# A change to a kernel

A Trainium2 kernel in Tile. Each change is traced through the code before it is run; then its result is given, and at the end why.

## The inputs

From the reference program:

~~~python
D_MODEL = 1024
BATCH = 1
SEQ = 256
DEPTH = 2
GDN_HEADS = 8
GDN_DK = 128
GDN_DV = 128
GDN_QK = GDN_HEADS * GDN_DK
GDN_WIDTH = GDN_HEADS * GDN_DV
GDN_CONV_CH = 2 * GDN_QK + GDN_WIDTH
CONV_WIDTH = 5
CHUNK = 64
DIFF_HEADS = 8
DIFF_DH = 64
DIFF_DV = 2 * DIFF_DH
DIFF_QK = DIFF_HEADS * 2 * DIFF_DH
DIFF_WIDTH = DIFF_HEADS * DIFF_DV
Q_BLOCK = 128
ROPE_THETA = 500000.0
ROPE_DIM = DIFF_DH // 4
EPS = 1e-6
_SEG = (GDN_QK, GDN_QK, GDN_WIDTH, 4 * GDN_HEADS, GDN_WIDTH,
        DIFF_QK, DIFF_QK, DIFF_WIDTH, DIFF_WIDTH, D_MODEL, D_MODEL)
N_IN = sum(_SEG)
SPLIT_IDX = tuple(sum(_SEG[:i + 1]) for i in range(len(_SEG) - 1))
kernel_name = "hybrid_gdn_diffattn_gated_merge_encoder"
_drawn_inputs = setup_inputs
def setup_inputs(seed: int = 0) -> dict:
    key = jax.random.key(seed)
    ks = jax.random.split(key, 16)
    f32 = jnp.float32
    x = jax.random.normal(ks[0], (BATCH, SEQ, D_MODEL), f32)
    positions = (jnp.arange(SEQ, dtype=jnp.int32)[None, :]
                 + jax.random.randint(ks[1], (BATCH, 1), 0, 4096, dtype=jnp.int32))
    norm_w = 1.0 + 0.02 * jax.random.normal(ks[2], (DEPTH, D_MODEL), f32)
    w_in = jax.random.normal(ks[3], (DEPTH, D_MODEL, N_IN), f32) * D_MODEL ** -0.5
    conv_w = jax.random.normal(ks[4], (DEPTH, CONV_WIDTH, GDN_CONV_CH), f32) * CONV_WIDTH ** -0.5
    a_log = jnp.log(jax.random.uniform(ks[5], (DEPTH, 2, GDN_HEADS), f32, 1.0, 16.0))
    dt = jnp.exp(jax.random.uniform(ks[6], (DEPTH, 2, GDN_HEADS), f32, math.log(1e-3), math.log(1e-1)))
    dt_bias = dt + jnp.log(-jnp.expm1(-dt))
    gdn_norm_w = 1.0 + 0.02 * jax.random.normal(ks[7], (DEPTH, GDN_DV), f32)
    diff_lambda = 0.1 * jax.random.normal(ks[8], (DEPTH, 4, DIFF_DH), f32)
    diff_subln_w = 1.0 + 0.02 * jax.random.normal(ks[9], (DEPTH, DIFF_DV), f32)
    w_pa = jax.random.normal(ks[10], (DEPTH, GDN_WIDTH, D_MODEL), f32) * GDN_WIDTH ** -0.5
    w_pb = jax.random.normal(ks[11], (DEPTH, DIFF_WIDTH, D_MODEL), f32) * DIFF_WIDTH ** -0.5
    w_out = jax.random.normal(ks[12], (DEPTH, D_MODEL, D_MODEL), f32) * D_MODEL ** -0.5
    final_norm_w = 1.0 + 0.02 * jax.random.normal(ks[13], (D_MODEL,), f32)
    return {"x": x, "positions": positions, "norm_w": norm_w, "w_in": w_in, "conv_w": conv_w,
            "a_log": a_log, "dt_bias": dt_bias, "gdn_norm_w": gdn_norm_w,
            "diff_lambda": diff_lambda, "diff_subln_w": diff_subln_w, "w_pa": w_pa,
            "w_pb": w_pb, "w_out": w_out, "final_norm_w": final_norm_w}
def setup_inputs(seed=0):
    import zlib
    import numpy as np
    out = dict(_drawn_inputs(seed))
    spreads = {}
    factors = {'norm_w': 2.785,
     'gdn_norm_w': 6.407,
     'diff_lambda': 3.625,
     'diff_subln_w': 8.0,
     'final_norm_w': 2.739}
    for name, (base, spread) in spreads.items():
        noise = np.random.default_rng([zlib.crc32(name.encode()), seed]).standard_normal(out[name].shape)
        drawn = base * np.exp(spread * noise) if base else spread * noise
        out[name] = __import__('jax').numpy.asarray(drawn.astype(out[name].dtype))
    for name, factor in factors.items():
        out[name] = (out[name] * factor).astype(out[name].dtype)
    return out
~~~

## The kernel

This version passes the check below. Parts that the changes do not touch are left out, as marked.

~~~python
import math
from contextlib import ExitStack, nullcontext
import concourse.bass as bass
import concourse.tile as tile
from concourse import mybir
from concourse._compat import with_exitstack
F32 = mybir.dt.float32
F32R = mybir.dt.float32r
I32 = mybir.dt.int32
AF = mybir.ActivationFunctionType
ALU = mybir.AluOpType
AX = mybir.AxisListType
PSUM = bass.MemoryType.PSUM
DRAM = bass.MemoryType.DRAM
P = 128
DM = 1024
KT = DM // P
SEQ = 256
NM = SEQ // P
DEPTH = 2
NH = 8
TAPS = 5
DH = 64
RD = 8
EPS = 1e-6
HP = None
WARM = 1
BIG = -1.0e30
INV_FREQ = [
# ... lines 30 to 38 left out
TWO_PI_A = 6.28125
TWO_PI_B = 1.93500518798828125e-3
TWO_PI_C = 2.0 * math.pi - TWO_PI_A - TWO_PI_B
C_QA, C_KA, C_VA, C_AB, C_ZA = 0, 1024, 2048, 3072, 3104
C_QB, C_KB, C_VB, C_ZB, C_GA, C_GB = 4128, 5152, 6176, 7200, 8224, 9248
# ... lines 44 to 62 left out
):
    nc = tc.nc
    V, S, G, T = nc.vector, nc.scalar, nc.gpsimd, nc.tensor
    def pool(name, bufs=1, space=None):
        kw = {} if space is None else {"space": space}
        return ctx.enter_context(tc.tile_pool(name=name, bufs=bufs, **kw))
    const = pool("const")
    wpool = pool("wpool")
    big = pool("big")
    work = pool("work", 2)
# ... lines 73 to 77 left out
    def bank(name):
        return ps_m.tile([P, 512], F32, tag="m", name=name)
    def banks2(name):
        return [ps_p.tile([P, 512], F32, tag="p", name=f"{name}{i}") for i in range(2)]
    def bank_c(name):
        return ps_c.tile([P, 512], F32, tag="c", name=name)
    def mid(ap, n):
        return ap.unsqueeze(1).to_broadcast([ap.shape[0], n] + list(ap.shape[1:]))
    def last(ap, n):
        return ap.unsqueeze(ap.ndim).to_broadcast(list(ap.shape) + [n])
    mark = {}
    ident = const.tile([P, P], F32, name="ident")
    tri = const.tile([P, 2, P], F32, name="tri")
# ... lines 91 to 93 left out
    id2 = const.tile([64, 32], F32, name="id2")
# ... lines 95 to 99 left out
    mhalf = const.tile([P, 16], F32, name="mhalf")
    phalf = const.tile([P, 16], F32, name="phalf")
    G.memset(mhalf, -0.5)
    G.memset(phalf, 0.5)
    pos_i = const.tile([P, NM], I32, name="pos_i")
    with nc.allow_non_contiguous_dma(reason="one position per partition"):
        G.dma_start(out=pos_i, in_=positions.rearrange("o (m p) -> p (o m)", p=P))
    def e4(name, tag):
        return [big.tile([P, NM, 512], F32, tag=tag, name=f"{name}_{i}", bufs=2) for i in range(2)]
    def heads4(ap):
        return ap.rearrange("p (h e) -> p h e", e=P)
    def rsqrt_rows(dst, src, scale, n, power=None):
        pre = small.tile([P, 16], F32, tag="rspre", name="rspre")
        G.tensor_scalar(pre[:, :n], src, scale, EPS, ALU.mult, ALU.add)
        mark["pow"] = G.tensor_tensor(dst, pre[:, :n], (power or mhalf)[:, :n], ALU.pow).ins
    def norm_row(w_row, nm):
        row = work.tile([P, DM], F32, tag="w4c", name=f"wr_{nm}", bufs=3)
        nc.scalar.dma_start(out=row[0:1, :], in_=w_row.unsqueeze(0))
        wb = [bank(f"wb_{nm}{i}") for i in range(2)]
        for i in range(2):
            T.matmul(wb[i], tri[0:1, 0, :], row[0:1, 512 * i : 512 * i + 512], start=True, stop=True)
        return wb
    def norm_weights(w_row, nm):
        wb = work.tile([P, DM], F32, tag="w4c", name=f"wb_{nm}", bufs=3)
        nc.sync.dma_start(out=wb, in_=w_row.partition_broadcast(P))
        return [wb[:, :512], wb[:, 512:]]
    def norm_tiles(nm, m):
        return (work.tile([P, DM], F32, tag="w4c", name=f"h_{nm}{m}", bufs=3),
                small.tile([P, 1], F32, tag="xr", name=f"xr_{nm}{m}"),
                small.tile([P, 2], F32, tag="xss", name=f"xss_{nm}{m}"))
    def norm_factor(xt_, m, h, r, ss, halves_):
        for i in halves_:
            sq = S.activation(h[:, 512 * i : 512 * i + 512], xt_[i][:, m, :], AF.Square,
                              accum_out=ss[:, i : i + 1]).ins
        V.tensor_tensor(r, ss[:, 0:1], ss[:, 1:2], ALU.add)
        rsqrt_rows(r, r, 1.0 / DM, 1)
        return sq
    def normed(xt_, wb, m, nm, after=None):
        h, r, ss = norm_tiles(nm, m)
        sq = norm_factor(xt_, m, h, r, ss, range(2))
        for i in range(2):
            cs = slice(512 * i, 512 * i + 512)
            with behind(after):
                hh = V.scalar_tensor_tensor(h[:, cs], xt_[i][:, m, :], r, wb[i],
                                            ALU.mult, ALU.mult).ins
        mark["norm", m] = sq, hh
        return h
    def split_T(dst, src, m, nm, bank=bank, w=None):
        pt = bank(f"pt_{nm}{m}")
        for j in range(4):
            tr = T.transpose(pt[:, j * P : (j + 1) * P], src[:, j, :], ident).ins
        mark["turn"] = tr
        ptv = pt.rearrange("p (j t) -> p j t", j=4)
        hi = dst[:, 0, :, m * P : (m + 1) * P]
        lo = dst[:, 1, :, m * P : (m + 1) * P]
        if w is None:
            a_ = S.copy(hi, ptv).ins
            mark["split"] = a_, V.tensor_tensor(lo, ptv, hi.bitcast(F32), ALU.subtract).ins
        else:
            S.activation(hi, ptv, AF.Copy, scale=w)
            V.scalar_tensor_tensor(lo, ptv, w, hi.bitcast(F32), ALU.mult, ALU.subtract)
    def pair(nm):
        return [big.tile([P, 2, 4, SEQ], F32R, tag="p8", name=f"{nm}_{i}", bufs=4) for i in range(2)]
    def behind(ins):
        return nullcontext() if ins is None else tc.issue_after(ins)
    def weights(w, c0, n, nm, homes=(None,) * 4, ahead=True, later=None, spare=()):
        for kp in range(4):
            act, dve = (later or {}).get(kp, (None, None))
            with tc.high_priority(offset=HP) if ahead and homes[kp] is None else nullcontext():
                if homes[kp] is not None:
                    hi, lo = homes[kp][:, 0], homes[kp][:, 1]
                else:
                    hi = wpool.tile([P, 2, 512], F32R, tag="hi", name=f"hi_{nm}{kp}", bufs=2)
                    lo = wpool.tile([P, 2, 512], F32R, tag="lo", name=f"lo_{nm}{kp}", bufs=2)
                if kp in spare:
                    raw = work.tile([P, 2, 512], F32, tag="w4a", name=f"raw_{nm}{kp}", bufs=2)
                else:
                    raw = wpool.tile([P, 2, 512], F32, tag="raw", name=f"raw_{nm}{kp}", bufs=3)
                nc.sync.dma_start(
                    out=raw[:, :, :n],
                    in_=w[kp * 256 : (kp + 1) * 256, c0 : c0 + n].rearrange("(k p) c -> p k c", p=P))
                with behind(act):
                    S.copy(hi[:, :, :n], raw[:, :, :n])
                with behind(dve):
                    V.tensor_tensor(lo[:, :, :n], raw[:, :, :n], hi[:, :, :n].bitcast(F32),
                                    ALU.subtract)
            for k in range(2):
                yield 2 * kp + k, hi[:, k, :n], lo[:, k, :n]
    def proj_tm(act, w, c0, n, evac, nm, places=(None,) * 4):
        accs = banks2(f"pp_{nm}")
        for kt, hi, lo in weights(w, c0, n, nm, places):
            for m in range(NM):
                ts_ = slice(m * P, (m + 1) * P)
                o = accs[m][:, :n]
                T.matmul(o, act[kt // 4][:, 0, kt % 4, ts_], hi, start=kt == 0, stop=False)
                T.matmul(o, act[kt // 4][:, 0, kt % 4, ts_], lo, start=False, stop=False)
                mark["proj"] = T.matmul(o, act[kt // 4][:, 1, kt % 4, ts_], hi, start=False,
                                        stop=kt == KT - 1).ins
        for m in range(NM):
            evac(m, accs[m][:, :n])
    def homes(tags, nm):
        for tag, n in tags:
            t_ = big.tile([P, n, 2, 2, 512], F32R, tag=tag, name=f"w{tag}_{nm}")
            for k in range(n):
                yield t_[:, k]
    def proj_by_tile(act, w, c0, evac, nm, places, later=None, turn=None, spare=(), between=None):
        accs = banks2(f"pp_{nm}")
        ws = []
        parts = weights(w, c0, 512, nm, places, ahead=False, later=later, spare=spare)
        if between is None:
            ws.extend(parts)
        for m in range(NM):
            ts_ = slice(m * P, (m + 1) * P)
            o = accs[m]
            for kt in range(KT):
                if len(ws) == kt:
                    if kt == 2:
                        between()
                    ws.append(next(parts))
                hi, lo = ws[kt][1:]
                if kt == 6 and turn and turn(m):
                    mark["proj"] = turn(m)
                ah, al = (act[kt // 4][:, part, kt % 4, ts_] for part in range(2))
                for a_, w_ in ((ah, hi), (ah, lo), (al, hi)):
                    with behind(mark.get("proj")):
                        mark["proj"] = T.matmul(o, a_, w_, start=kt == 0 and a_ is ah and w_ is hi,
                                                stop=kt == KT - 1 and a_ is al).ins
            evac(m, o)
            yield
    def proj_fm(act, w, c0, evac, nm):
        accs = [a.rearrange("p (b t) -> p b t", b=2) for a in banks2(f"pf_{nm}")]
        for kt, hi, lo in weights(w, c0, 512, nm, later=mark.pop("later", None)):
            for b in range(4):
                cs = slice(b * P, (b + 1) * P)
# ... lines 234 to 245 left out
    halves = (slice(0, 64), slice(64, P))
    def silu2(dst, ps):
        S.activation(dst, ps, AF.Tanh, scale=0.5)
        V.scalar_tensor_tensor(dst, dst, 1.0, ps, ALU.add, ALU.mult)
    def srcdst(d, mm):
        return (2 * mm, 2 * mm + 1) if d == 0 else (2 * mm + 1, 2 * mm)
    U_ = big.tile([P, 2, 16, P], F32, name="U_")
    zeros = U_[:, 0, 0:4, :].rearrange("p t i -> p (t i)")
# ... lines 254 to 263 left out
    def prenorm(m, xt_, wb_, l_, after=None):
        h = normed(xt_, wb_, m, f"n{l_}", after)
        for i in range(2):
            split_T(hT[i], heads4(h[:, 512 * i : 512 * i + 512]), m, f"h{l_}{i}", bank_c)
            mark["turn", m, i], mark["split", m, i] = mark["turn"], mark["split"]
    hT = pair("hT0")
    prenorm(0, xt, wb, 0)
    for l in range(DEPTH):
        lam0 = 0.8 - 0.6 * math.exp(-0.3 * l)
        wl = w_in[l]
        vb = e4(f"vb{l}", "ev")
        def evac_v(i):
            def evac(m, ps):
                S.copy(vb[i][:, m, :], ps)
            return evac
        places = list(homes((("A", 1), ("ktm", 1), ("vtm", 1), ("B", 1)), f"vb{l}"))
        later, between = {}, None
        if l == 0:
            def between():
                prenorm(1, xt, wb, 0, mark["split", 0, 1][1])
                for kp in range(1, 4):
                    later[kp] = None, mark["norm", 1][1]
        else:
            later = {2: mark["norm", 0], 3: mark["split", 0, 0]}
            mark["later"] = {0: mark["norm", 1], 1: mark["norm", 1]}
        for _ in proj_by_tile(hT, wl, C_VB, evac_v(0), f"vb{l}0", places,
                              later=later, spare=() if l else (1, 3), between=between,
                              turn=lambda m: None if m or not l else mark["turn", 1, 0]):
            pass
        if l == 0:
            norms = mark["pow"]
            with tc.issue_after(norms):
                G.memset(U_, 0.0)
            pos_f = const.tile([P, NM], F32, name="pos_f")
            with tc.issue_after(mark["norm", 1][1]):
                V.tensor_copy(pos_f, pos_i)
            freq = const.tile([P, RD], F32, name="freq")
            for i, f in enumerate(INV_FREQ):
                V.memset(freq[:, i : i + 1], f)
            ang = const.tile([P, NM, RD], F32, name="ang")
            for m in range(NM):
                V.tensor_scalar(ang[:, m, :], freq, pos_f[:, m : m + 1], None, ALU.mult)
            turns = const.tile([P, NM, RD], F32, name="turns")
            turns_i = const.tile([P, NM, RD], I32, name="turns_i")
            V.tensor_scalar(turns, ang, 1.0 / (2.0 * math.pi), None, ALU.mult)
            V.tensor_copy(turns_i, turns)
            V.tensor_copy(turns, turns_i)
            for c in (TWO_PI_A, TWO_PI_B, TWO_PI_C):
                V.scalar_tensor_tensor(ang, turns, -c, ang, ALU.mult, ALU.add)
            PI_IN = 3.1415925
            V.tensor_scalar(ang, ang, PI_IN, -PI_IN, ALU.min, ALU.max)
            sin = const.tile([P, NM, RD], F32, name="sin")
            cos = const.tile([P, NM, RD], F32, name="cos")
            ang2 = const.tile([P, NM, RD], F32, name="ang2")
            over = const.tile([P, NM, RD], F32, name="over")
            V.tensor_scalar(ang2, ang, math.pi / 2, None, ALU.add)
            V.tensor_scalar(over, ang2, math.pi, None, ALU.is_gt)
            V.scalar_tensor_tensor(ang2, over, -2.0 * math.pi, ang2, ALU.mult, ALU.add)
            V.tensor_scalar(ang2, ang2, PI_IN, -PI_IN, ALU.min, ALU.max)
        cw_rows = work.tile([TAPS * 24, P], F32, tag="cwr", name=f"cwr{l}", bufs=1)
# ... lines 324 to 326 left out
        cw = small.tile([P, TAPS, 24], F32, tag="cw", name=f"cw{l}")
        V.tensor_copy(cw.rearrange("p t b -> p (t b)"), cw_ps[:, : TAPS * 24])
        prm = small.tile([P, 2, 16], F32, tag="prm", name=f"prm{l}")
        with tc.issue_after(norms):
            G.dma_start(out=prm[:, 0, :],
                        in_=a_log[l].rearrange("d h -> (d h)").partition_broadcast(P))
        with tc.issue_after(norms):
            G.dma_start(out=prm[:, 1, :],
                        in_=dt_bias[l].rearrange("d h -> (d h)").partition_broadcast(P))
        nega = small.tile([P, 16], F32, tag="nega", name=f"nega{l}")
        S.activation(nega, prm[:, 0, :], AF.Exp)
        V.tensor_scalar(nega, nega, -1.0, None, ALU.mult)
        nw = small.tile([P, 2], F32, tag="nw", name=f"nw{l}")
        with nc.allow_non_contiguous_dma(reason="one weight per partition"):
            with tc.issue_after(norms):
                G.dma_start(out=nw[:, 0:1], in_=gdn_norm_w[l].unsqueeze(1))
            with tc.issue_after(norms):
                G.dma_start(out=nw[:, 1:2], in_=diff_subln_w[l].unsqueeze(1))
        lp = work.tile([P, 4, DH], F32, tag="w2c", name=f"lp{l}", bufs=3)
        with tc.issue_after(norms):
            G.dma_start(out=lp.rearrange("p a b -> p (a b)"),
                        in_=diff_lambda[l].rearrange("a b -> (a b)").partition_broadcast(P))
        lq = work.tile([P, 2, DH], F32, tag="w2c", name=f"lq{l}", bufs=3)
        for i in range(2):
            V.tensor_tensor(lq[:, i, :], lp[:, 2 * i, :], lp[:, 2 * i + 1, :], ALU.mult)
        ls = small.tile([P, 2], F32, tag="ls", name=f"ls{l}")
        V.tensor_reduce(ls, lq, AX.X, ALU.add)
        ls_ = S.activation(ls, ls, AF.Exp).ins
        if l == 0:
            for t_, a_ in ((sin, ang), (cos, ang2)):
                with tc.issue_after(ls_):
                    ls_ = S.activation(t_, a_, AF.Sin).ins
        neglam = small.tile([P, 1], F32, tag="neglam", name=f"neglam{l}")
        V.scalar_tensor_tensor(neglam, ls[:, 1:2], -lam0, ls[:, 0:1], ALU.add, ALU.subtract)
        sqj = work.tile([P, P], F32, tag="sqj", name=f"sqj{l}", bufs=1)
        qkT = [big.tile([P, 2, 4, SEQ], F32, tag="p8", name=f"qkT{l}_{i}", bufs=4) for i in range(2)]
        def qk_part(s_, i):
                def evac_qk(m, ps):
                    st = work.tile([P, 512], F32, tag="w2a", name=f"stg{l}{s_}{i}{m}", bufs=2)
                    S.copy(st, ps)
                    g_ = st.rearrange("p (g e) -> p g e", e=DH)
                    x12 = g_[:, :, 0 : 2 * RD].rearrange("p g (x r) -> p g x r", x=2)
                    both = lambda t_: mid(mid(t_[:, m, :], 2), 8)
                    r4 = small.tile([P, 2, 8, 2, RD], F32, tag="r4", name=f"r4{l}{s_}{i}{m}", bufs=1)
                    V.tensor_tensor(r4[:, 0], x12, both(cos), ALU.mult)
                    V.tensor_tensor(r4[:, 1], x12, both(sin), ALU.mult)
                    V.tensor_tensor(x12[:, :, 0], r4[:, 0, :, 0], r4[:, 1, :, 1], ALU.subtract)
                    V.tensor_tensor(x12[:, :, 1], r4[:, 0, :, 1], r4[:, 1, :, 0], ALU.add)
                    pt = bank(f"qkt{l}{m}{s_}{i}")
                    for b in range(4):
                        T.transpose(pt[:, b * P : (b + 1) * P], st[:, b * P : (b + 1) * P], ident)
                    S.mul(qkT[i][:, s_, :, m * P : (m + 1) * P],
                          pt.rearrange("p (b t) -> p b t", b=4), (DH ** -0.5, 1.0)[s_])
                proj_tm(hT, wl, (C_QB, C_KB)[s_] + 512 * i, 512, evac_qk, f"qk{l}{s_}{i}")
        def vb_part(i):
            proj_tm(hT, wl, C_VB + 512 * i, 512, evac_v(i), f"vb{l}{i}")
        ab = small.tile([P, NM, 32], F32, tag="ab", name=f"ab{l}")
        wab = wpool.tile([P, 2, 512], F32, tag="raw", name=f"wab{l}", bufs=3)
        wab = wab.rearrange("p a b -> p (a b)")[:, : KT * 32].rearrange("p (k c) -> p k c", k=KT)
        nc.sync.dma_start(out=wab, in_=wl[:, C_AB : C_AB + 32].rearrange("(k p) c -> p k c", p=P))
        wabr = wpool.tile([P, 2, 512], F32R, tag="hi", name=f"wabr{l}", bufs=2)
        wabr = wabr.rearrange("p a b -> p (a b)")[:, : KT * 64].rearrange("p (k c) -> p k c", k=KT)
        S.copy(wabr[:, :, 0:32], wab)
        V.tensor_tensor(wabr[:, :, 32:64], wab, wabr[:, :, 0:32].bitcast(F32), ALU.subtract)
        abp = ps_p.tile([P, 512], F32, tag="p", name=f"abp{l}")
        for kt in range(KT):
            for part in range(2):
                T.matmul(abp[0:64, :SEQ], wabr[:, kt, :], hT[kt // 4][:, part, kt % 4, :],
                         start=kt == 0 and part == 0, stop=kt == KT - 1 and part == 1)
        abT = work.tile([64, SEQ], F32, tag="w2c", name=f"abT{l}", bufs=3)
        S.copy(abT, abp[0:64, :SEQ])
        abq = bank_c(f"abq{l}")
        for m in range(NM):
            T.matmul(abq[:, m * 32 : (m + 1) * 32], abT[:, m * P : (m + 1) * P], id2,
                     start=True, stop=True)
        V.tensor_copy(ab.rearrange("p m c -> p (m c)"), abq[:, :64])
        a_ = small.tile([P, NM, 32], F32, tag="ga_", name=f"ga_{l}")
        V.tensor_scalar(a_[:, :, 0:16], ab[:, :, 0:16], -1.0, None, ALU.mult)
        V.tensor_tensor(a_[:, :, 16:32], ab[:, :, 16:32], mid(prm[:, 1, :], NM), ALU.add)
        e_ = small.tile([P, NM, 40], F32, tag="ge_", name=f"ge_{l}")
        ev = e_[:, :, 0:32]
        V.scalar_tensor_tensor(ev, a_, -1.0, a_, ALU.mult, ALU.min)
        S.activation(ev, ev, AF.Exp)
        V.tensor_scalar(ev, ev, 1.0, None, ALU.add)
        kq = big.tile([P, NH, NM, 2, P], F32, tag="kq", name=f"kq{l}")
        ktm = big.tile([P, NM, NH, P], F32, tag="ktm", name=f"ktm{l}")
        vtm = big.tile([P, NM, NH, P], F32, tag="vtm", name=f"vtm{l}")
        ssk = small.tile([P, NM, NH], F32, tag="ssk", name=f"ssk{l}")
        ssq = small.tile([P, NM, NH], F32, tag="ssq", name=f"ssq{l}")
        nrm = small.tile([P, NM, NH], F32, tag="nrm", name=f"nrm{l}")
        def conv(seg, c_base, slot, g):
            def evac_conv(acc, b0):
                vf = []
                for b in range(2):
                    j4 = b0 + b
                    cb = c_base // P + 4 * g + j4
                    ca = work.tile([P, SEQ], F32, tag="conv", name=f"cv{seg}{l}{g}{j4}", bufs=2)
                    S.activation(ca, acc[:, b, :], AF.Copy, scale=cw[:, 2, cb : cb + 1])
                    for j in (0, 1, 3, 4):
                        sft = j - 2
                        o0, o1 = max(0, -sft), SEQ - max(0, sft)
                        V.scalar_tensor_tensor(ca[:, o0:o1], acc[:, b, o0 + sft : o1 + sft],
                                               cw[:, j, cb : cb + 1], ca[:, o0:o1],
                                               ALU.mult, ALU.add)
                    th = work.tile([P, SEQ], F32, tag="vf", name=f"th{seg}{l}{g}{j4}", bufs=2)
                    S.activation(th, ca, AF.Tanh, scale=0.5)
                    if slot is None:
                        f_ = th.rearrange("p (m t) -> p m t", m=NM)
                    else:
                        f_ = kq[:, 4 * g + j4, :, slot, :]
                    mark["conv"] = V.scalar_tensor_tensor(
                        f_, th.rearrange("p (m t) -> p m t", m=NM), 1.0,
                        ca.rearrange("p (m t) -> p m t", m=NM), ALU.add, ALU.mult).ins
                    vf.append(f_)
                pt = bank_c(f"ct{seg}{l}{g}{b0}")
# ... lines 442 to 450 left out
                if seg == "k":
                    S.copy(ktm[:, :, bs, :].rearrange("p m b d -> p b m d"), ptv)
                ss = ssk if seg == "k" else ssq
                for b in range(2):
                    for m in range(NM):
# ... lines 456 to 459 left out
        gdr = dram.tile([NM, 8, 2, P], F32, tag="gdr", name=f"gdr{l}")
        lnc = small.tile([P, 2, NM, NH], F32, tag="lnc", name=f"lnc{l}")
        nE = small.tile([P, 4, NH], F32, tag="nE", name=f"nE{l}")
        E_ = small.tile([P, 4, NH], F32, tag="E_", name=f"E_{l}")
        def log_decays():
            kss = e_[:, :, 32:40]
            V.tensor_scalar(kss, ssk, 4.0 * EPS, None, ALU.add)
            kh = small.tile([P, NM, NH], F32, tag="kh", name=f"kh{l}")
            V.tensor_scalar(kh, kss, 1.0 / 16.0, None, ALU.mult)
            G.tensor_tensor(nrm.rearrange("p m h -> p (m h)"), kh.rearrange("p m h -> p (m h)"),
                            phalf, ALU.pow)
            S.activation(e_, e_, AF.Ln)
            V.scalar_tensor_tensor(ev, a_, 0.0, ev, ALU.max, ALU.add)
            for d in range(2):
                V.scalar_tensor_tensor(lnc[:, d], ev[:, :, d * 8 : d * 8 + 8], -1.0, kss,
                                       ALU.mult, ALU.subtract)
            glog = small.tile([P, NM, 16], F32, tag="glog", name=f"glog{l}")
            V.tensor_tensor(glog, ev[:, :, 16:32], mid(nega, NM), ALU.mult)
# ... lines 478 to 483 left out
            grow = work.tile([8, 4, P], F32, tag="w2c", name=f"grow{l}", bufs=3)
# ... lines 485 to 491 left out
            ngc = small.tile([P, 4, NH], F32, tag="ngc", name=f"ngc{l}")
# ... lines 493 to 495 left out
            V.tensor_tensor(lnc.rearrange("p d c h -> p (d c) h"), lnc.rearrange("p d c h -> p (d c) h"),
                            ngc, ALU.add)
        A = big.tile([P, 2, NM, 4, P], F32, tag="A", name=f"A{l}")
        B = big.tile([P, NM, NH, 2, P], F32, tag="B", name=f"B{l}")
        kds = small.tile([P, 2, NH], F32, tag="kds", name=f"kds{l}")
        def gram(nm, g, c, slot):
            gp = bank_c(f"{nm}{l}{g}{c}")
            for j4 in range(4):
                kqh = kq[:, 4 * g + j4, c]
                T.matmul(gp[:, j4 * P : (j4 + 1) * P], kqh[:, 0, :], kqh[:, slot, :],
                         start=True, stop=True)
            return heads4(gp)
        def decays(g, c):
# ... lines 509 to 512 left out
            end = (P - 1) * (1 - c)
            G.tensor_tensor(kds[:, c, hs4], dec[:, c, :, end], lnc[:, c, c, hs4], ALU.add)
            for d in range(2):
                sg = 1 - 2 * d
# ... lines 517 to 522 left out
        def weigh_k(g, c):
            dec = B[:, c, 4 * g : 4 * g + 4].rearrange("p h d i -> p d h i")
            dsum = work.tile([P, 4, P], F32, tag="w2c", name=f"dsum{l}{g}{c}", bufs=3)
            V.tensor_tensor(dsum, dec[:, 0], dec[:, 1], ALU.add)
            V.tensor_tensor(A[:, g, c], gram("kk", g, c, 0), dsum, ALU.mult)
        def weigh_q(g, c):
            bv = B[:, c, 4 * g : 4 * g + 4]
            V.tensor_tensor(bv, gram("kq", g, c, 1).unsqueeze(2).to_broadcast([P, 4, 2, P]), bv, ALU.mult)
        osb = lambda g, c: kq[:, 4 * g : 4 * g + 4, c, 1, :]
        adr = dram.tile([4, 16, 32, 32], F32, tag="adr", name=f"adr{l}")
        udr = dram.tile([2, 4, 2, 16, 32, 32], F32, tag="udr", name=f"udr{l}")
        la, lt, X = (work.tile([P, 32, 32], F32, tag="w4c", name=f"{nm}{l}", bufs=3) for nm in ("la", "lt", "X"))
        tmp = work.tile([P, 256], F32, tag="fstmp", name=f"fstmp{l}", bufs=1)
        def turn_blocks():
            S.activation(kds, kds, AF.Exp)
            Av = A.rearrange("p g c h i -> p (g c h) i")
            for b in range(4):
                G.dma_start(out=adr[b].rearrange("t j i -> j t i"), in_=Av[blk(b), :, blk(b)])
            adv = adr.rearrange("b t j i -> (b t) j i")
            G.dma_start(out=la[0:64], in_=adv)
            G.dma_start(out=lt[64:P], in_=adv)
            G.memset(X, 0.0)
            G.memset(X.rearrange("p c i -> p (c i)")[:, 0:1024:33], 1.0)
        def take_blocks():
            with tc.issue_after(mark["conv"]):
                V.tensor_copy(la[64:P], lt[64:P].rearrange("p j i -> p i j"))
        def substitute(j0, j1):
            for j in range(j0, j1):
                ni, nr = 31 - j, j + 1
                tv = tmp[:, : nr * ni].rearrange("p (c i) -> p c i", c=nr)
                V.tensor_tensor(tv, mid(la[:, j, j + 1 :], nr), last(X[:, :nr, j], ni), ALU.mult)
                V.tensor_tensor(X[:, :nr, j + 1 :], X[:, :nr, j + 1 :], tv, ALU.subtract)
        def spread_blocks():
            V.tensor_copy(lt, X.rearrange("p c i -> p i c"))
            for d in range(2):
                ps_ = slice(64 * d, 64 * d + 64)
                for w, src_ in enumerate((X, lt) if d == 0 else (lt, X)):
                    G.dma_start(out=udr[w, :, :, 8 * d : 8 * d + 8].rearrange("b g t j i -> (b g) (t j i)"),
                                in_=src_[ps_].rearrange("p j i -> p (j i)"))
        tix = lambda d, c, j4: (2 * d + c) * 4 + j4
        flat = lambda ap: ap.rearrange("p b e -> p (b e)")
        every = [(c, j4) for c in range(NM) for j4 in range(4)]
        def in_step(*gens):
            gens = list(gens)
            while gens:
                gens = [g_ for g_ in gens if next(g_, True) is None]
        def merges(g):
            U = U_[:, g]
            T64 = work.tile([P, 16, 64], F32, tag="w4c", name=f"T64{l}{g}", bufs=3)
# ... lines 572 to 584 left out
            y64 = work.tile([P, NM, 4, 32], F32, tag="w2c", name=f"y64{l}{g}", bufs=3)
# ... lines 586 to 622 left out
            y128 = work.tile([P, NM, 4, 64], F32, tag="w2c", name=f"y128{l}{g}", bufs=3)
            for c, j4 in every:
                for d in range(2):
                    ha, hb = halves[d], halves[1 - d]
                    T.matmul(y128p[hb, c, j4, :], A[ha, g, c, j4, hb], T64[ha, tix(d, c, j4), :],
                             start=True, stop=True)
            S.copy(y128, y128p)
            yield
            zt128 = v4(bank_c(f"zt128{l}{g}"))
# ... lines 632 to 640 left out
        def chunks(g):
            U = U_[:, g]
            h0 = 4 * g
            hs4 = slice(h0, h0 + 4)
            def four(nm, lhs, rhs):
                ps = bank_c(f"{nm}{l}{g}")
                for j4 in range(4):
                    T.matmul(ps[:, j4 * P : (j4 + 1) * P], lhs(j4), rhs(j4), start=True, stop=True)
                return ps
            y1 = [A[:, g, d] for d in range(2)]
            st = [ktm[:, d, hs4, :] for d in range(2)]
            y2 = [vtm[:, 1 - d, hs4, :] for d in range(2)]
            for d in range(2):
                ps = four(f"y1p{d}", lambda j: U[:, tix(d, d, j), :], lambda j: vtm[:, d, h0 + j, :])
                S.copy(flat(y1[d]), ps)
            yield
            for d in range(2):
                G.tensor_tensor(st[d], st[d], last(kds[:, d, hs4], P), ALU.mult)
                ps = four(f"sp{d}", lambda j: st[d][:, j, :], lambda j: y1[d][:, j, :])
                S.copy(flat(st[d]), ps)
            yield
            for d in range(2):
                cs = 1 - d
                ps = four(f"ks{d}", lambda j: kq[:, h0 + j, cs, 0, :], lambda j: st[d][:, j, :])
                for j4 in range(4):
                    V.scalar_tensor_tensor(y2[d][:, j4, :], ps[:, j4 * P : (j4 + 1) * P],
                                           nE[:, 2 * d + cs, h0 + j4 : h0 + j4 + 1],
                                           y2[d][:, j4, :], ALU.mult, ALU.add)
            yield
            for d in range(2):
                cs = 1 - d
                ps = four(f"y2p{d}", lambda j: U[:, tix(d, cs, j), :], lambda j: y2[d][:, j, :])
                S.copy(flat(y2[d]), ps)
                ps = four(f"qs{d}", lambda j: kq[:, h0 + j, cs, 1, :], lambda j: st[d][:, j, :])
                for j4 in range(4):
                    S.activation(osb(g, cs)[:, j4, :], ps[:, j4 * P : (j4 + 1) * P], AF.Copy,
                                 scale=E_[:, 2 * d + cs, h0 + j4 : h0 + j4 + 1])
            yield
            for c in range(NM):
                po = bank_c(f"po{l}{g}{c}")
                for j4 in range(4):
                    for d in range(2):
                        yy = y1[d] if d == c else y2[d]
                        T.matmul(po[:, j4 * P : (j4 + 1) * P], B[:, c, h0 + j4, d, :], yy[:, j4, :],
                                 start=d == 0, stop=d == 1)
                V.tensor_tensor(osb(g, c), heads4(po), osb(g, c), ALU.add)
            yield
        s_all = small.tile([P, NH, 2, NM], F32, tag="s_all", name=f"s_all{l}")
        ssb = small.tile([P, NM, NH], F32, tag="ssb", name=f"ssb{l}")
        ob = e4(f"ob{l}", "eo")
        def head(h):
            es = work.tile([P, 2, NM, SEQ], F32, tag="w4a", name=f"es{l}{h}", bufs=2)
            mx = small.tile([P, 2, NM], F32, tag="mx", name=f"mx{l}{h}")
            sp = banks2(f"sc{l}{h}")
            for qt in range(NM):
                for n in (1, 0):
                    rows = slice(64 * n, 64 * n + 64)
                    with nullcontext() if n else tc.high_priority(offset=HP):
                        mm = T.matmul(sp[n][:, qt * SEQ : (qt + 1) * SEQ],
                                      qkT[h // 4][rows, 0, h % 4, qt * P : (qt + 1) * P],
                                      qkT[h // 4][rows, 1, h % 4, :], start=True, stop=True)
                    if qt or not n:
                        tc.keep_in_program_order(mm)
            for n in range(2):
                spv = sp[n].rearrange("p (q k) -> p q k", q=NM)
                V.tensor_reduce(mx[:, n, :], spv, AX.X, ALU.max, negate=True)
                for qt in range(NM):
                    S.activation(es[:, n, qt, :], spv[:, qt, :], AF.Exp, bias=mx[:, n, qt : qt + 1],
                                 accum_out=s_all[:, h, n, qt : qt + 1])
            cc = small.tile([P, NM], F32, tag="cc", name=f"cc{l}{h}")
            V.reciprocal(cc, s_all[:, h, 1, :])
            V.scalar_tensor_tensor(cc, s_all[:, h, 0, :], neglam, cc, ALU.mult, ALU.mult)
            ap_ = bank(f"at{l}{h}")
            aT = work.tile([P, NM, SEQ], F32, tag="w2a", name=f"aT{l}{h}", bufs=2)
            for qt in range(NM):
                V.scalar_tensor_tensor(es[:, 0, qt, :], es[:, 1, qt, :], cc[:, qt : qt + 1],
                                       es[:, 0, qt, :], ALU.mult, ALU.add)
                for kt in range(NM):
                    T.transpose(ap_[:, kt * SEQ + qt * P : kt * SEQ + (qt + 1) * P],
                                es[:, 0, qt, kt * P : (kt + 1) * P], ident)
            S.copy(aT.rearrange("p k q -> p (k q)"), ap_)
            op_ = bank(f"av{l}{h}")
            for qt in range(NM):
                for kt in range(NM):
                    T.matmul(op_[:, qt * P : (qt + 1) * P], aT[:, kt, qt * P : (qt + 1) * P],
                             vb[h // 4][:, kt, h % 4 * P : h % 4 * P + P], start=kt == 0, stop=kt == NM - 1)
            oh = ob[h // 4][:, :, h % 4 * P : h % 4 * P + P]
            S.copy(oh, op_[:, :SEQ].rearrange("p (q e) -> p q e", q=NM))
            for qt in range(NM):
                S.activation(sqj[:, :P], oh[:, qt, :], AF.Square, accum_out=ssb[:, qt, h : h + 1])
        zb = e4(f"zb{l}", "ex")
        za = [work.tile([P, NM, 512], F32, tag="w4c", name=f"za{l}_{i}", bufs=3) for i in range(2)]
        def z_part(z, c_base, nm, i):
            def evac_z(m, ps):
                silu2(z[i][:, m, :], ps)
            proj_tm(hT, wl, c_base + 512 * i, 512, evac_z, f"{nm}{l}{i}")
        conv("k", C_KA, 0, 0)
# ... lines 738 to 748 left out
        decays(1, 1)
        weigh_k(1, 1)
        turn_blocks()
        weigh_q(0, 0)
        weigh_q(0, 1)
        conv("q", C_QA, 1, 1)
        take_blocks()
        qk_part(0, 1)
        weigh_q(1, 0)
        weigh_q(1, 1)
        substitute(0, 31)
        spread_blocks()
        conv("v", C_VA, None, 0)
        qk_part(1, 0)
        conv("v", C_VA, None, 1)
        qk_part(1, 1)
        head(0)
        z_part(zb, C_ZB, "zb", 0)
        head(1)
        z_part(zb, C_ZB, "zb", 1)
        head(2)
        head(3)
        z_part(za, C_ZA, "za", 0)
        in_step(merges(0), merges(1))
        head(4)
        head(5)
        in_step(chunks(0), chunks(1))
        z_part(za, C_ZA, "za", 1)
        head(6)
        head(7)
        r0 = small.tile([P, NM, NH], F32, tag="r0", name=f"r0{l}")
        V.reciprocal(r0, s_all[:, :, 0, :].rearrange("p h q -> p q h"))
        rb = small.tile([P, NM, NH], F32, tag="rb", name=f"rb{l}")
        V.tensor_tensor(ssb, ssb, r0, ALU.mult)
        V.tensor_tensor(ssb, ssb, r0, ALU.mult)
        rsqrt_rows(rb.rearrange("p q h -> p (q h)"), ssb.rearrange("p q h -> p (q h)"), 1.0 / P, 16)
        V.scalar_tensor_tensor(rb, rb, 0.5 * (1.0 - lam0), r0, ALU.mult, ALU.mult)
        def gated(o_, z_, r_, nw_, yT, nm):
            for i in range(2):
                for m in range(NM):
                    zv, ov = heads4(z_[i][:, m, :]), o_(i, m)
                    for j in range(4):
                        V.scalar_tensor_tensor(ov[:, j, :], ov[:, j, :],
                                               r_[:, m, 4 * i + j : 4 * i + j + 1],
                                               zv[:, j, :], ALU.mult, ALU.mult)
                    split_T(yT[i], ov, m, f"{nm}{i}", w=nw_)
        ybT = pair(f"ybT{l}")
        gated(lambda i, m: heads4(ob[i][:, m, :]), zb, rb, nw[:, 1:2], ybT, f"yb{l}")
        def gate(c_base, nm, tag):
            gt = e4(nm, tag)
            for i in range(2):
                def evac_g(m, ps, i=i):
                    S.activation(gt[i][:, m, :], ps, AF.Tanh, scale=0.5)
                proj_tm(hT, wl, c_base + 512 * i, 512, evac_g, f"{nm}{i}")
            return gt
        def branch(yT, w_, gt, nm):
            for i in range(2):
                def evac_p(m, ps, i=i):
                    gs = gt[i][:, m, :]
                    V.scalar_tensor_tensor(gs, gs, 1.0, ps, ALU.add, ALU.mult)
                proj_tm(yT, w_, 512 * i, 512, evac_p, f"{nm}{i}")
        gtb = gate(C_GB, f"gb{l}", "ev")
        branch(ybT, w_pb[l], gtb, f"pb{l}")
        gta = gate(C_GA, f"ga{l}", "eo")
        rq2 = small.tile([P, NM, NH], F32, tag="rq2", name=f"rq2{l}")
        rq = small.tile([P, NM, NH], F32, tag="rq", name=f"rq{l}")
        V.tensor_scalar(rq2, ssq, 0.25 * P, EPS * P, ALU.mult, ALU.add)
        G.tensor_tensor(rq.rearrange("p c h -> p (c h)"), rq2.rearrange("p c h -> p (c h)"),
                        mhalf, ALU.pow)
        V.tensor_tensor(rq2, rq, rq, ALU.mult)
        sso = small.tile([P, NM, NH], F32, tag="sso", name=f"sso{l}")
        for m in range(NM):
            for h in range(NH):
                S.activation(sqj[:, :P], osb(h // 4, m)[:, h % 4, :], AF.Square,
                             accum_out=sso[:, m, h : h + 1])
        V.tensor_tensor(sso, sso, rq2, ALU.mult)
        ro = small.tile([P, NM, NH], F32, tag="ro", name=f"ro{l}")
        rsqrt_rows(ro.rearrange("p c h -> p (c h)"), sso.rearrange("p c h -> p (c h)"), 1.0 / P, 16)
        V.scalar_tensor_tensor(ro, ro, 0.5, rq, ALU.mult, ALU.mult)
        yaT = pair(f"yaT{l}")
        gated(osb, za, ro, nw[:, 0:1], yaT, f"ya{l}")
        branch(yaT, w_pa[l], gta, f"pa{l}")
        mT = pair(f"mT{l}")
        for i in range(2):
            for m in range(NM):
                V.tensor_tensor(gta[i][:, m, :], gta[i][:, m, :], gtb[i][:, m, :], ALU.add)
                split_T(mT[i], heads4(gta[i][:, m, :]), m, f"mg{l}{i}")
        xt = e4(f"xt{l + 1}", "ex")
        for i in range(2):
            nc.sync.dma_start(out=xt[i], in_=xdr[:, i])
        def evac_o(i):
            def evac(m, ps):
                xs = xt[i][:, m, :]
                V.scalar_tensor_tensor(xs, ps, 0.5, xs, ALU.mult, ALU.add)
            return evac
        proj_tm(mT, w_out[l], 0, 512, evac_o(0), f"o{l}0",
                [None, None] + list(homes((("ktm", 1), ("vtm", 1)), f"o{l}0")))
        more = l + 1 < DEPTH
        wb = norm_weights(norm_w[l + 1] if more else final_norm_w, f"n{l + 1}")
        o_last = proj_by_tile(mT, w_out[l], 512, evac_o(1), f"o{l}1",
                              list(homes((("kq", 2), ("B", 2)), f"o{l}1")),
                              turn=lambda m: mark["turn", 0, 0] if m and more else None)
        outs = []
        for m in range(NM if not more else 0):
            outs.append(norm_tiles("nf", m))
            h, r, ss = outs[m]
            S.activation(h[:, 512:], xt[0][:, m, :], AF.Square, accum_out=ss[:, 0:1])
            V.tensor_tensor(h[:, :512], xt[0][:, m, :], wb[0], ALU.mult)
        if more:
            hT = pair(f"hT{l + 1}")
            xdr = dram.tile([P, 2, NM, 512], F32, tag="xdr", name=f"xdr{l}")
        for m, _ in enumerate(o_last):
            if more:
                prenorm(m, xt, wb, l + 1)
            else:
                h, r, ss = outs[m]
                hv = h.rearrange("p (i d) -> p i d", i=2)
                norm_factor(xt, m, h, r, ss, (1,))
                S.activation(hv[:, 0], hv[:, 0], AF.Copy, scale=r)
                V.scalar_tensor_tensor(hv[:, 1], xt[1][:, m, :], r, wb[1], ALU.mult, ALU.mult)
                for i in range(2):
                    nc.sync.dma_start(out=out[0, m * P : (m + 1) * P, 512 * i : 512 * i + 512],
                                      in_=hv[:, i])
        if more:
            for i in range(2):
                with behind(mark["pow"] if i else None):
                    G.dma_start(out=xdr[:, i], in_=xt[i])
_INS = ["x", "positions", "norm_w", "w_in", "conv_w", "a_log", "dt_bias", "gdn_norm_w",
        "diff_lambda", "diff_subln_w", "w_pa", "w_pb", "w_out", "final_norm_w"]
def kernel(**inputs):
# ... lines 879 to 883 left out
    for name in _INS:
        a = _np.ascontiguousarray(inputs[name])
        arrays[f"in_{name}_dram"] = a
        args.append(nc.dram_tensor(f"in_{name}_dram", a.shape, mybir.dt.from_np(a.dtype),
                                   kind="ExternalInput").ap())
    args.append(nc.dram_tensor("out_0_dram", (1, SEQ, DM), F32, kind="ExternalOutput").ap())
    with tile.TileContext(nc, schedule_with_timeline_sim=True) as tc:
        hybrid_encoder(tc, *args)
    r = _run(nc, [arrays], core_ids=[0])
    return r.results[0]["out_0_dram"]
~~~

## The check

Each version is built for the chip and then run in the instruction-level simulator with its race detector on. The run must end, and the outputs must be finite and agree with the reference within bounds. A version can fail by a data race, a semaphore race, a deadlock, NaN or inf, wrong values, a read of memory that it has not written, or a refusal by the build. The simulator fills memory that was never written with NaN and refuses most reads of bytes that still belong to an earlier tile. Tile gives a tile its slot at its first write; tiles of one tag take their slots in the order in which the code first writes them, while other ready work may be reordered; a deadlock over slots is found when the kernel is built.

## Change 1, to the kernel above

~~~diff
--- before.py
+++ after.py
@@ -284,10 +284,11 @@
                 for kp in range(1, 4):
                     later[kp] = None, mark["norm", 1][1]
         else:
-            later = {2: mark["norm", 0], 3: mark["split", 0, 0]}
+            later = {0: (None, mark["evac_o", 1, 0]), 1: (mark["norm", 0][0], mark["norm", 0][1]),
+                     2: mark["norm", 0], 3: mark["split", 0, 0]}
             mark["later"] = {0: mark["norm", 1], 1: mark["norm", 1]}
         for _ in proj_by_tile(hT, wl, C_VB, evac_v(0), f"vb{l}0", places,
-                              later=later, spare=() if l else (1, 3), between=between,
+                              later=later, spare=(1, 3), between=between,
                               turn=lambda m: None if m or not l else mark["turn", 1, 0]):
             pass
         if l == 0:
@@ -386,8 +387,11 @@
         nc.sync.dma_start(out=wab, in_=wl[:, C_AB : C_AB + 32].rearrange("(k p) c -> p k c", p=P))
         wabr = wpool.tile([P, 2, 512], F32R, tag="hi", name=f"wabr{l}", bufs=2)
         wabr = wabr.rearrange("p a b -> p (a b)")[:, : KT * 64].rearrange("p (k c) -> p k c", k=KT)
-        S.copy(wabr[:, :, 0:32], wab)
-        V.tensor_tensor(wabr[:, :, 32:64], wab, wabr[:, :, 0:32].bitcast(F32), ALU.subtract)
+        late = mark["norm", 1] if l else (None, None)
+        with behind(late[0]):
+            S.copy(wabr[:, :, 0:32], wab)
+        with behind(late[1]):
+            V.tensor_tensor(wabr[:, :, 32:64], wab, wabr[:, :, 0:32].bitcast(F32), ALU.subtract)
         abp = ps_p.tile([P, 512], F32, tag="p", name=f"abp{l}")
         for kt in range(KT):
             for part in range(2):
@@ -769,13 +773,13 @@
         head(2)
         head(3)
         z_part(za, C_ZA, "za", 0)
-        in_step(merges(0), merges(1))
         head(4)
         head(5)
-        in_step(chunks(0), chunks(1))
+        in_step(merges(0), merges(1))
         z_part(za, C_ZA, "za", 1)
         head(6)
         head(7)
+        in_step(chunks(0), chunks(1))
         r0 = small.tile([P, NM, NH], F32, tag="r0", name=f"r0{l}")
         V.reciprocal(r0, s_all[:, :, 0, :].rearrange("p h q -> p q h"))
         rb = small.tile([P, NM, NH], F32, tag="rb", name=f"rb{l}")
@@ -825,7 +829,8 @@
         ro = small.tile([P, NM, NH], F32, tag="ro", name=f"ro{l}")
         rsqrt_rows(ro.rearrange("p c h -> p (c h)"), sso.rearrange("p c h -> p (c h)"), 1.0 / P, 16)
         V.scalar_tensor_tensor(ro, ro, 0.5, rq, ALU.mult, ALU.mult)
-        yaT = pair(f"yaT{l}")
+        yaT = big.tile([P, 2, 2, 4, SEQ], F32R, tag="B", name=f"yaT{l}")
+        yaT = [yaT[:, i] for i in range(2)]
         gated(osb, za, ro, nw[:, 0:1], yaT, f"ya{l}")
         branch(yaT, w_pa[l], gta, f"pa{l}")
         mT = pair(f"mT{l}")
@@ -839,14 +844,14 @@
         def evac_o(i):
             def evac(m, ps):
                 xs = xt[i][:, m, :]
-                V.scalar_tensor_tensor(xs, ps, 0.5, xs, ALU.mult, ALU.add)
+                mark["evac_o", i, m] = V.scalar_tensor_tensor(xs, ps, 0.5, xs, ALU.mult, ALU.add).ins
             return evac
         proj_tm(mT, w_out[l], 0, 512, evac_o(0), f"o{l}0",
                 [None, None] + list(homes((("ktm", 1), ("vtm", 1)), f"o{l}0")))
         more = l + 1 < DEPTH
         wb = norm_weights(norm_w[l + 1] if more else final_norm_w, f"n{l + 1}")
         o_last = proj_by_tile(mT, w_out[l], 512, evac_o(1), f"o{l}1",
-                              list(homes((("kq", 2), ("B", 2)), f"o{l}1")),
+                              list(homes((("kq", 2), ("B", 2)), f"o{l}1")), spare=(1, 3),
                               turn=lambda m: mark["turn", 0, 0] if m and more else None)
         outs = []
         for m in range(NM if not more else 0):
~~~

### Trace

1. The hunks, in order.
   - Layer-1 value projection: `later` gains entries 0 and 1, and `spare` becomes `(1, 3)` in both layers. This touches tags `raw` and `w4a` and some issue edges.
   - The `wab` split (tag `raw` into `wabr`, tag `hi`) gains edges on `mark["norm", 1]` in layer 1.
   - `merges` moves behind `head(5)` and `chunks` behind `head(7)`. Tags `w4c`, `w2c`, PSUM `c`, and tiles `A`, `B`, `U_`, `ktm`, `vtm`, `kq` are involved.
   - `yaT` leaves tag `p8` for one tile in tag `B`.
   - `evac_o` records its Vector instruction in `mark`.
   - The second output projection gets `spare=(1, 3)`.

2. New keys. Could `mark["evac_o", 1, 0]` be missing when layer 1 builds `later`? In layer 0, `for m, _ in enumerate(o_last)` drives the generator, which runs `evac(m, o)` before each `yield`. The closure is `evac_o(1)`, so trip m=0 writes key (1, 0) and trip m=1 writes (1, 1). `prenorm(0, ...)` then sets `mark["norm", 0] = sq, hh`, and `prenorm(1, ...)` sets the other. All exist before l=1 begins. At l=0 the `else` branch is not taken.

3. Engines of those edges. `act, dve = (later or {}).get(kp, ...)` unpacks (None, evac), then (sq, hh). The evac and `hh` come from `V`, and `sq` from `S`. `behind(act)` encloses `S.copy` and `behind(dve)` encloses `V.tensor_tensor`, so each edge lies on the right queue, and None gives `nullcontext()`.

4. Can those edges close a cycle in layer 1? kp0 writes home `A`, whose old readers include the layer-0 merges and chunks. Its low-part subtraction follows evac (1, 0), which depends on the m=0 output matmuls. Those need output weights and `mT`, and neither depends on layer-1 weights. kp1 writes home `ktm`, last read by the first output projection, and waits for `sq` and `hh` of m=0. These need evac (1, 0), the Pool power and the norm weights `wb`. None needs a layer-1 weight.
   The m=1 output matmuls wait at kt=6 for `mark["turn", 0, 0]`, which needs `hh` of m=0, again upstream. At kt=6 the layer-1 matmuls wait for `mark["turn", 1, 0]`, from `prenorm(1)`, which uses output-projection results and the norm weights `wb`. All edges point to earlier traced work.

5. Staging in `w4a`. A `raw` tile is 2 * 512 * 4 = 4096 bytes. `es` is 2 * 2 * 256 * 4 = 4096, so the tag does not grow. First writes in order: es of head 6, es of head 7, output raw kp1, output raw kp3, layer-1 raw kp1, layer-1 raw kp3, then es of layer-1 head 0.
   With two slots, output kp1 takes the slot of head 6 after its transposes of `es[:, 0]`. Layer-1 kp1 takes output kp1's slot after its copy and subtraction. Layer-1 kp3 does likewise with kp3. Every release precedes in program order, and the DMA fills all 512 columns because n=512. Layer 1's own output projection repeats this after its head 7. Nothing unwritten is read.

6. Tag `raw` with three slots. The order near the boundary is output kp0, kp2, layer-1 kp0, kp2, `wab`, then the first conv's kp0. Does holding layer-1 kp0 until evac (1, 0) stall the sync queue against something evac needs? The new residual `xt` and `wb` are loaded by DMAs traced earlier, and output kp0 and kp2 precede in the same tag; kp1 and kp3 are in `w4a`, with only es tiles in front. The held slots block only later weights.

7. The `wab` edges. `late` in layer 1 is (`sq`, `hh`) of m=1; in layer 0 both are None. `wabr` takes one `hi` slot; the first conv's kp0 takes the other, and its kp1 wants `wabr` released by the `abp` matmuls. Those need `hT`, complete after `prenorm(1)`, and `wabr`, complete after `hh`. Neither waits on conv weights. The columns 0:32 are still written before the subtraction reads them, a dependence Tile tracks across engines.

8. The moved merges, in tag `w4c` with three slots. First writes were la, lt, X, za0, T64_0, T64_1, za1. Now: `z_part(za, ..., 0)` writes za0; `merges` writes both T64; `z_part(za, ..., 1)` writes za1. The order is identical, because the heads between use `w4a`, `w2a`, and PSUM `m` and `p`. za0 and both T64 fill three slots. za1 needs a T64 release; the printed T64 reader is the `y128p` matmul in `merges`, and `chunks` names `U`, not T64. Some lines of `merges` are left out; the printed ones leave no later T64 reader.

9. The moved chunks. They read `U_`, `A`, `ktm`, `vtm`, `kq`, `kds`, `nE`, `E_` and `B`. Do heads 4 to 7 or the z projections overwrite any of these? Heads write es, mx, cc, aT, `s_all`, `sqj`, `ob` and `ssb`; z writes `zb` or `za`. None is shared. Consumers of the chunk results come after: `sso` squares `osb`, and `gated(osb, za, ...)` follows. In `chunks`, `y1` overwrites `A` only after `merges` has been traced, still true. `r0` and `ssb` read head results only, and all eight heads still precede them. PSUM tag `c` is used in the same sequence of merges then chunks.

10. `yaT` in tag `B`. Bytes per partition: 2 * 2 * 4 * 256 * 4 = 16384. The tile `B` is 2 * 8 * 2 * 128 * 4 = 16384, and the output home is 2 * 2 * 2 * 512 * 4 = 16384. No growth. The tag has one slot, as `big = pool("big")` defaults to 1.
    First writes per layer: value home, `B`, `yaT`, output home, next value home. `B` is last read by the `po` matmuls in `chunks`, which precede `gated` for ya. `yaT` is last read by `branch(yaT, w_pa[l], ...)`, before the output home's weights are traced. Does `yaT` need the slot while something producing it still needs `B`? `gated` reads `osb`, `za` and `ro`, and `osb` is finished once `po` has been added, so the slot frees first.

11. Shapes: `yaT[:, i]` is [P, 2, 4, 256]. `dst[:, 0, :, m * P : ...]` gives [P, 4, 128], matching `ptv`; m=0 and m=1 fill both token halves of both parts for i=0 and 1. The matmul reads `act[kt // 4][:, part, kt % 4, ts_]`, i.e. indices 0..1, 0..3 and both halves. Every byte read has been written. ScalarE and VectorE write SBUF here from a PSUM source, which the Trainium skill's PSUM page permits (one PSUM input per Vector instruction). Both SBUF inputs start at partition 0.

12. Knock-on in `p8`, four slots: hT two, qkT two, ybT after qkT, and now mT after hT. hT is last read by the gate for `gta`, before mT is written. The next hT takes ybT's slots, free after `branch(ybT, ...)`; the next qkT takes mT's, free after `o_last`. hT of the next layer is written while mT is read, and the two hold distinct slots.

13. The weighing. Arithmetic is unchanged; only order, staging slots and one home move. The riskiest access is the `yaT` write into the single `B` slot. It is closed by the `po` matmuls in `chunks` preceding `gated(osb, za, ...)`, and by `branch(yaT, ...)` preceding the output home. The lesser risk is a build-time slot cycle from the added layer-1 edges, and every edge followed points to earlier work. The forecast is that the version passes.

Verdict before the run: it passes the check (chance of passing: 88 in 100).

### Result

The version passed the check.

## Why change 1 passed

A near version deadlocked:

~~~text
DeadlockException: Deadlock detected!
Tile T6401_2602 (needed by I-2603, InstMemset from kernel.py::576) is waiting for a slot of tag 'w4c' of pool 'work' (bufs=3); all of that tag's slots are held by T6400_2595, za0_0_361, za0_1_362.
Tile raw_vb101_4152 (needed by I-4153, InstDMACopy from kernel.py::178) is waiting for a slot of tag 'w4a' of pool 'work' (bufs=2); all of that tag's slots are held by raw_o011_4026, raw_o013_4034.
Tile wkq_o01_4015 (needed by I-4028, InstTensorCopy from kernel.py::182) is waiting for a slot of tag 'kq' of pool 'big' (bufs=1); all of that tag's slots are held by kq0_336.
[cut]
~~~

From that version to this one:

~~~diff
--- before.py
+++ after.py
@@ -772,13 +772,13 @@
         z_part(zb, C_ZB, "zb", 1)
         head(2)
+        head(3)
         z_part(za, C_ZA, "za", 0)
-        head(3)
         head(4)
+        head(5)
+        in_step(merges(0), merges(1))
         z_part(za, C_ZA, "za", 1)
-        in_step(merges(0), merges(1))
-        head(5)
         head(6)
+        head(7)
         in_step(chunks(0), chunks(1))
-        head(7)
         r0 = small.tile([P, NM, NH], F32, tag="r0", name=f"r0{l}")
         V.reciprocal(r0, s_all[:, :, 0, :].rearrange("p h q -> p q h"))
~~~

The weak place is tag `w4c` with `bufs=3`. `T64` is allocated once per `merges(g)`, and `in_step(merges(0), merges(1))` alternates the two generators, so both tiles are live together. The gate tiles `za[0]` and `za[1]` share the tag and are held until `gated(osb, za, ro, ...)`, which needs `osb` from `chunks`, which needs `U_` from `merges`.

This version writes `z_part(za, C_ZA, "za", 0)`, then the merges, then `z_part(za, C_ZA, "za", 1)`. `za[0]` and two `T64` tiles make three. `za[1]` is first written later, into a `T64` slot that frees without it.

The near version put `z_part(za, C_ZA, "za", 1)` ahead of the merges. Its message names that state: `T6401_2602`, needed by the memset I-2603, waits while `T6400_2595`, `za0_0_361` and `za0_1_362` hold all three slots. The gate tiles cannot free before the merges finish. `T6400_2595` likely cannot free because `merges(0)`'s later tiles queue behind `merges(1)`'s in shared tags; part of that code is left out.

The waits on `kq0_336` and on `raw_o011_4026` and `raw_o013_4034` are likely downstream.

The deciding rule is first writes in code order into three slots, from the stated Tile behaviour, the code and the message.

On a chip. No chip run of this version is shown, and a pass in the simulator leaves that open.

The trace in hindsight. The forecast was right. Step 8 decided it: it listed the `w4c` first writes, found "The order is identical", and saw that `za0` and both `T64` fill the three slots before `za1`. 

Step 8 rested on left-out lines of `merges` for the last `T64` reader; the pass settles that doubt for the build. Step 12 guessed which `p8` slots `mT` and the next `hT` take: `ybT`'s last reader is traced before `hT`'s, so either pair may be free first, and the four slots suffice either way. Step 13 ranked the `B` slot above the `w4c` order that the near run broke. The pass also settles the added layer-1 edges and the `w4a` staging in the build.

To carry over. When calls that share a pool tag are reordered, list that tag's first writes in the new code order and count the tiles alive at once, counting generators stepped together as simultaneous. A long-lived tile moved ahead of them can take the slot that they need to finish.
